# A change to a kernel

A Trainium2 kernel in raw Bass. Each change is traced through the code before it is run; then its result is given, and at the end why.

## The inputs

From the reference program:

~~~python
D_MODEL = 1024
BATCH = 1
SEQ = 256
DEPTH = 2
GRID_W = 64
CTX_LEN = 256
HEAD_DIM = 64
N_Q_HEADS = 8
N_KV_HEADS = 2
Q_PER_KV = N_Q_HEADS // N_KV_HEADS
ATTN_WIDTH = N_Q_HEADS * HEAD_DIM
KV_WIDTH = N_KV_HEADS * HEAD_DIM
N_FOURIER_GROUPS = 8
FOURIER_GROUP_DIM = 64
FOURIER_WIDTH = N_FOURIER_GROUPS * FOURIER_GROUP_DIM
MIX_WIDTH = ATTN_WIDTH + FOURIER_WIDTH
IN_WIDTH = ATTN_WIDTH + 2 * KV_WIDTH + FOURIER_WIDTH
WINDOW = 128
BLOCK = 128
FFN_HIDDEN = -(-8 * D_MODEL // (3 * 256)) * 256
ROPE_THETA = 10000.0
ROPE_PAIRS_PER_AXIS = HEAD_DIM // 4
RMS_EPS = 1e-6
N_MOD = 6
NEG_INF = -1e30
CHUNK = 64
D_RWKV = D_MODEL // 2
RWKV_HEAD = 64
RWKV_HEADS = D_RWKV // RWKV_HEAD
LORA_W = 64
LORA_A = 64
LORA_V = 32
LORA_G = 160
RWKV_GN_EPS = 64e-5
D_MLSTM = D_MODEL // 2
MLSTM_HEADS = 4
MLSTM_HEAD = D_MLSTM // MLSTM_HEADS
CONV_W = 4
MLSTM_NORM_EPS = 1e-5
D_FF = ((8 * D_MODEL // 3 + 255) // 256) * 256
NORM_EPS = 1e-6
HALF = 0.5
N_GATE = 2 * D_MODEL
def setup_inputs(seed=0):
    out = dict(first_inputs(seed))
    for name, value in second_inputs(seed + 1).items():
        if name != "x":
            out[name + "_2"] = value
    return out
def setup_inputs(seed=0):
    import zlib
    import numpy as np
    out = dict(_drawn_inputs(seed))
    spreads = {}
    factors = {'sink': 8.0,
     'rw_w_up_2': 4.106,
     'rw_a0_2': 3.311,
     'rw_k_k_2': 4.796,
     'rw_k_a_2': 2.863,
     'rw_gn_w_2': 3.502,
     'rw_gn_b_2': 7.171,
     'vres_bias_2': 62.32,
     'ml_conv_b_2': 8.0,
     'ml_i_bias_2': 64.0,
     'ml_norm_w_2': 3.248,
     'vres_down_2': 8.0,
     'vres_up_2': 8.0,
     'ffn2_norm_2': 3.263}
    for name, (base, spread) in spreads.items():
        noise = np.random.default_rng([zlib.crc32(name.encode()), seed]).standard_normal(out[name].shape)
        drawn = base * np.exp(spread * noise) if base else spread * noise
        out[name] = __import__('jax').numpy.asarray(drawn.astype(out[name].dtype))
    for name, factor in factors.items():
        out[name] = (out[name] * factor).astype(out[name].dtype)
    return out
~~~

## The kernel

This version passes the check below. Parts that the changes do not touch are left out, as marked.

~~~python
from contextlib import ExitStack
import numpy as np
import concourse.bass as bass
from concourse import mybir
F32 = mybir.dt.float32
F32R = mybir.dt.float32r
ALU = mybir.AluOpType
ACT = mybir.ActivationFunctionType
AX_X = mybir.AxisListType.X
P = 128
D = 1024
T = 256
KD = D // P
# ... lines 14 to 18 left out
QT = 4
# ... lines 20 to 35 left out
BATCHES = [0, ADA_FIRST, ADA_FIRST + ADA_STEP0, ADA_FIRST + 2 * ADA_STEP0, ADA_FIRST + 2 * ADA_STEP0 + ADA_STEP1,
           LAYERS * NMOD // 2]
PAIRS = 8
# ... lines 39 to 127 left out
class Steps:
    def __init__(self, names):
        self.place = {n: i + 1 for i, n in enumerate(names)}
        self.count = len(names)
    def at(self, name, rnd):
        return rnd * self.count + self.place[name]
def program(nc, wa, wd, c1_in, c2_in, vec_in, small_in, four_in, x_in, ctx_in, out):
    with ExitStack() as ctx:
        def sb(name, *shape, dtype=F32):
            return ctx.enter_context(nc.sbuf_tensor(name, [P, *shape], dtype))
        def sem(name):
            return ctx.enter_context(nc.semaphore(name))
        ring_a = sb("ring_a", 2, 2, KD, P)
# ... lines 141 to 154 left out
        negsink = sb("negsink", LAYERS * 8)
        ada_rows = sb("ada_rows", 2, 2 * P)
        vfirst = sb("vfirst", QT, T)
        h_parts = sb("h_parts", KD, 2, T, dtype=F32R)
        h_hi, h_lo = h_parts[:, :, 0, :], h_parts[:, :, 1, :]
# ... lines 160 to 165 stand in the diff
        SPLIT = 3 * 2 * 2 * KD * P + 2 * 2 * T
        def four_tiles(v):
            return v.rearrange("p k c -> p (k c)").rearrange("p (j t) -> p j t", t=T)
        yb_hi, yb_lo = four_tiles(w_lo[:, 1, 0]), four_tiles(w_lo[:, 0, 0])
        ya_hi, ya_lo = four_tiles(d_hi[:, 0]), four_tiles(d_lo[:, 0])
        ps = ctx.enter_context(nc.psum_tensor("ps", [P, 8, 512], F32))
# ... lines 172 to 189 left out
        mixin = h2
# ... lines 191 to 239 left out
        rows4 = work[0:4, rows_at:rows_at + 3 * T].rearrange("p (a b) -> p a b", b=T)
        row_m, row_f, row_g = (rows4[:, i, :] for i in range(3))
        ya, yb = gg, bhc
        inv_norm = tmp[0:8, 3, :]
        umix = work[:, 6 * QT * T:8 * QT * T].rearrange("p (a b) -> p a b", b=T)
# ... lines 245 to 250 stand in the diff
        vec_loaded, c2_loaded, const_loaded, small_loaded, out_stored = (
            sem(n) for n in ("vec_loaded", "c2_loaded", "const_loaded", "small_loaded", "out_stored"))
        cs_zero, cs_ready, ada_early, ada_row, ada_turned, ada_free, gain_ready = (
            sem(n) for n in ("cs_zero", "cs_ready", "ada_early", "ada_row", "ada_turned", "ada_free", "gain_ready"))
        onto_scaled, onto_part = sem("onto_scaled"), sem("onto_part")
        norm_sq, norm_sum, norm_part, norm_tok, norm_rt, norm_rstd, norm_all, norm_scaled, norm_out = (
            sem(n) for n in ("norm_sq", "norm_sum", "norm_part", "norm_tok", "norm_rt", "norm_rstd", "norm_all",
                             "norm_scaled", "norm_out"))
        proj_ready, proj_free = sem("proj_ready"), sem("proj_free")
        hi_a, hi_d, v_ready, hh_ready, hl_ready = (
            sem(n) for n in ("hi_a", "hi_d", "v_ready", "hh_ready", "hl_ready"))
        hl_tail, h_whole = sem("hl_tail"), sem("h_whole")
        final_part = sem("final_part")
        dn_bank, h2_lat = sem("dn_bank"), sem("h2_lat")
        gu_done, dn_done, sg_ready, hid_mul, hid_rounded, hid_ready, ffn_out = (
            sem(n) for n in ("gu_done", "dn_done", "sg_ready", "hid_mul", "hid_rounded", "hid_ready", "ffn_out"))
        gate_summed, up_summed = sem("gate_summed"), sem("up_summed")
        resid = sem("resid")
        rope_rot, rope_sin, rope_cos, rope_out = (sem(n) for n in ("rope_rot", "rope_sin", "rope_cos", "rope_out"))
        fo_dft, fo_fu, fo_ch, fo_fm, fo_w, fo_out = (
            sem(n) for n in ("fo_dft", "fo_fu", "fo_ch", "fo_fm", "fo_w", "fo_out"))
        at_sc, at_win, at_mx, at_nm, at_exp, at_snk, at_den, at_rd, at_pn, at_tr, at_pt, at_pv, at_o = (
            sem(f"at_{n}") for n in ("sc", "win", "mx", "nm", "exp", "snk", "den", "rd", "pn", "tr", "pt", "pv", "o"))
        z_zero, kab, z_diff = sem("z_zero"), sem("kab"), sem("z_diff")
        rw_v, rw_a, rw_p, vres_v, vres_a, vres_p, lev_v, lev_a, lev_p, lev_g, ch_v, ch_a, ch_p = (
            sem(n) for n in ("rw_v", "rw_a", "rw_p", "vres_v", "vres_a", "vres_p", "lev_v", "lev_a", "lev_p", "lev_g",
                             "ch_v", "ch_a", "ch_p"))
        ml_v, ml_a, ml_p = (sem(n) for n in ("ml_v", "ml_a", "ml_p"))
        mh_arg, mh_s, mh_em, mh_nd, mh_am, mh_pm, mh_ee, mh_ems, mh_dn, mh_abs, mh_rc, mh_h = (
            sem(f"mh_{n}") for n in ("arg", "s", "em", "nd", "am", "pm", "ee", "ems", "dn", "abs", "rc", "h"))
        t_hi_ready, t_half, t_even, t_done, t_free = (
            sem(n) for n in ("t_hi_ready", "t_half", "t_even", "t_done", "t_free"))
        br_part, br_free = (sem(n) for n in ("br_part", "br_free"))
        b_hi, b_half, b_even, b_done, u_hi, u_lo = (
            sem(n) for n in ("b_hi", "b_half", "b_even", "b_done", "u_hi", "u_lo"))
        yb_h, yb_l, ya_part, ya_h, ya_l = (sem(n) for n in ("yb_h", "yb_l", "ya_part", "ya_h", "ya_l"))
# ... lines 287 to 314 left out
        split_id = {key: i for i, key in enumerate(k for k in order if k[0] in ("pre_ffn", "ffn1", "mix", "ffn2"))}
# ... lines 316 to 320 left out
        for i, key in enumerate(order):
# ... lines 322 to 332 left out
        for name, count in ada_parts:
            ada_from[name] = n
            n += count
# ... lines 336 to 341 left out
        for l in range(LAYERS):
            stages += [ada_stage(f"B{l}"), (f"proj1{l}", A_B1[l], PROJ1, None), ada_stage(f"L{l}")]
            stages.append((f"out1{l}", A_B1[l] + PROJ1, OUT1, None))
# ... lines 345 to 354 left out
        chunk0, n = {}, 0
        for name, _, count, _ in stages:
            chunk0[name] = n
            n += count - thirds.get(name, 0)
        tile0, first0, n, m = {}, {}, 0, 0
# ... lines 360 to 370 stand in the diff
            return batch_of(ada_from[f"L{l}"] + which * ADA_STEP0)
        def ada_chunk(g):
            name = [m for m, _ in ada_parts if ada_from[m] <= g][-1]
            i = g - ada_from[name]
            return chunk0[f"ada{name}"] + i - ((i + 1) // 3 if f"ada{name}" in thirds else 0)
# ... lines 376 to 413 left out
        def token_cols(l, which):
            return slice(which * T, which * T + T)
        block = ctx.enter_context(nc.Block())
        @block.sync
        def _(sp):
            def load_a(c, slot, src, wait=True):
                if wait:
                    sp.wait_ge(a_used, c - 1)
                sp.dma_start(ring_a[:, slot].rearrange("p a b c -> p (a b c)"), src).then_inc(a_loaded[slot], 16)
# ... lines 423 to 430 left out
            def load_thirds(name, first, count):
                c0, n0 = chunk0[name], in_thirds[name]
# ... lines 433 to 442 left out
                for i in range(3 * thirds[name], count):
                    c = c0 + i - thirds[name]
                    load_a(c, c % 2, wa[first + i])
            for name, first, count, call in stages:
                c0 = chunk0[name]
                if name in in_thirds:
                    load_thirds(name, first, count)
                    continue
                if call is None:
# ... lines 452 to 459 left out
                    pairs = (count - i) // 2
# ... lines 461 to 465 left out
                    if (count - i) % 2:
                        load_a(c0 + count - 1, (c0 + count - 1) % 2, wa[first + count - 1])
# ... lines 468 to 485 left out
            for i in range(PIECES):
                k = slice(i * KD // PIECES, (i + 1) * KD // PIECES)
# ... lines 488 to 491 left out
        def _(pool):
            def rest_h(key):
                sid = split_id[key]
                for k in range(KD if sid < SHARED else POOL_REST):
# ... lines 496 to 498 left out
                    nc.gpsimd.tensor_tensor(h_lo[:, k, :], nsq[:, k, :], h_hi[:, k, :].bitcast(F32), ALU.subtract)\
# ... lines 500 to 503 left out
            pool.wait_ge(fo_out, 3 * QT)
            nc.gpsimd.memset(z[:, :, 0:1], 0.0).then_inc(z_zero, 1)
            for l in range(LAYERS):
# ... lines 507 to 509 left out
                def rest_t(t, i=None):
                    n, c = l * NT2 + t, chunk0[f"proj2{l}"] + t // 2
                    wait(pool, t_hi_ready, n + 1, i, 4)
                    for part in range(2):
                        k = slice(part * KD // 2, (part + 1) * KD // 2)
                        done = t_half if part == 0 else a_used if last_of_chunk(t) else t_even
                        nc.gpsimd.tensor_tensor(t_lo[:, t % 2, k], ring_a[:, c % 2, t % 2, k],
                                                t_hi[:, t % 2, k].bitcast(F32), ALU.subtract).then_inc(done, 1)
# ... lines 518 to 525 left out
                for e in range(NB):
                    slot, c = (e + 1) % 2, chunk0[f"br{l}"] + e // 2
                    pool.wait_ge(b_hi, l * NB + e + 1)
                    for part in range(2):
                        k = slice(part * KD // 2, (part + 1) * KD // 2)
                        done = b_half if part == 0 else a_used if e % 2 else b_even
                        nc.gpsimd.tensor_tensor(t_lo[:, slot, k], ring_a[:, c % 2, e % 2, k],
                                                t_hi[:, slot, k].bitcast(F32), ALU.subtract).then_inc(done, 1)
                rest_h(("ffn2", l, 0))
        @block.scalar
        def _(act):
# ... lines 537 to 544 left out
            def norm(key, src, call=None, ready=None, onto=None, first=None, also=None, summed=None, between=None):
# ... lines 546 to 551 left out
                for i in range(PIECES):
                    k = slice(i * KD // PIECES, (i + 1) * KD // PIECES)
# ... lines 554 to 574 left out
            def norm_squares(src, onto=None, pieces=range(PIECES)):
                for i in pieces:
                    k = slice(i * KD // PIECES, (i + 1) * KD // PIECES)
# ... lines 578 to 582 left out
            def norm_rows(key):
                act.wait_ge(norm_sum, n_id[key] + 1)
                nc.scalar.copy(nrt[:, :], ps[:, norm_bank(key), 0:T]).then_inc(norm_part, 1)
# ... lines 586 to 592 left out
            def round_a(call, f, i=None, parts=range(2)):
                c, t = chunk0[f"ffn{call}"] + f, call * FT + f
                n = 16 * (c // 2 + 1)
                act.wait_ge(a_loaded[c % 2], n if i is None else i * 16 + n)
                wait(act, gu_done, t - 1, i)
                for part in parts:
                    nc.scalar.copy(w_hi[:, f % 2, part], ring_a[:, c % 2, part]).then_inc(hi_a, 1)
            def round_d(call, f, i=None):
# ... lines 601 to 604 left out
                nc.scalar.copy(d_hi[:, f % 2], ring_d[:, d % 2]).then_inc(hi_d, 1)
            def round_h(sid, modulated=None, ks=range(KD)):
                for k in ks:
                    act.wait_ge(v_ready, sid * KD + k + 1)
                    if modulated is None:
                        nc.scalar.copy(h_hi[:, k, :], nsq[:, k, :]).then_inc(hh_ready, 1)
                    else:
# ... lines 612 to 614 left out
                        nc.scalar.activation(h_hi[:, k, :], hn[:, k, :], ACT.Identity, scale=gains(k), bias=shift(k))\
# ... lines 616 to 647 left out
            def tile_ready(stage, i):
                if i % 2:
                    act.wait_ge(a_used, chunk0[stage] + i // 2 + 1)
                else:
                    act.wait_ge(proj_ready, first0[stage] + i // 2 + 1)
            def empty(stage, i, dst, cols=slice(0, T)):
                tile_ready(stage, i)
                src = ps[:, 4 + (tile0[stage] + i) % 2, cols]
                if len(dst.shape) == 3:
                    src = src.rearrange("p (a b) -> p a b", b=P)
                nc.scalar.copy(dst, src).then_inc(proj_free, 1)
            def fourier(call, l, which):
                for j in range(QT):
                    act.wait_ge(fo_dft, call * QT + j + 1)
                    nc.scalar.copy(fu[:, j, :], ps[:, j, :]).then_inc(fo_fu, 1)
                for j in range(QT):
                    act.wait_ge(fo_ch, call * QT + j + 1)
                    nc.scalar.copy(fm[:, j, :], ps[:, j, 0:T]).then_inc(fo_fm, 1)
                for j in range(QT):
                    act.wait_ge(fo_w, call * QT + j + 1)
                    nc.scalar.copy(mixin[:, QT + j, token_cols(l, which)], ps[:, j, T:2 * T]).then_inc(fo_out, 1)
            def attention(call, l, which):
# ... lines 670 to 681 left out
                def turned(w, kv):
# ... lines 683 to 685 left out
                        act.wait_ge(at_pv, g - 1)
                    nc.scalar.copy(pt[:, u % 2, 0:n_keys // P, :],
                                   ps[:, 2 + u % 2, 0:n_keys].rearrange("p (a b) -> p a b", b=P)).then_inc(at_pt, 1)
                def out_pair(w):
                    blk, j = w // 4, w % 4
# ... lines 691 to 696 stand in the diff
                            exps(w, kv)
                        for kv in range(2):
                            sinks(w, kv)
                    if 1 <= w <= PAIRS:
                        for kv in range(2):
# ... lines 702 to 709 stand in the diff
                    act.wait_ge(ada_early, early_chunk(last) + 1)
                elif third_chunk(last) is not None:
                    act.wait_ge(third_used, third_chunk(last) + 1)
                else:
                    act.wait_ge(a_used, ada_chunk(last) + 1)
                nc.scalar.copy(ada_rows[:, u, :], ps[:, 4 + u, 0:T]).then_inc(ada_row, 1)
# ... lines 716 to 727 left out
            fcall = acall = 0
            for l in range(LAYERS):
# ... lines 730 to 751 left out
                def empty_k(i):
                    tile_ready(stage, i)
                    bank = 4 + (tile0[stage] + i) % 2
                    nc.scalar.copy(raw[:, 0, 0:T], ps[:, bank, 0:T])
                    nc.scalar.copy(kall[:, T:2 * T], ps[:, bank, T:2 * T]).then_inc(proj_free, 1)
                def empty_q(i, j):
                    empty(stage, i, raw[:, 1 + j, 0:n_q], slice(0, n_q))
                def empty_u(i, j):
                    empty(stage, i, u_tok[:, 0:n_blk, j * P:(j + 1) * P], slice(0, n_blk * P))
                if l == 0:
# ... lines 762 to 764 left out
                    empty(stage, 1 + QT, v_tok, slice(0, 2 * T))
                    for j in range(QT):
                        empty_u(2 + QT + j, j)
                else:
# ... lines 769 to 788 left out
                    empty(stage, 9, v_tok, slice(0, 2 * T))
                for which in ([0, 1] if l == 0 else [0]):
                    fourier(fcall, l, which)
                    attention(acall, l, which)
                    fcall += 1
                    acall += 1
                acc = ps[:, 0:4, :].rearrange("p a (b t) -> p (a b) t", t=T)
# ... lines 796 to 802 stand in the diff
                            nc.scalar.activation(warm[:, at:at + 1], const("one"), ACT.Sqrt)
                        act.wait_ge(proj_free, tile0[f"out1{l}"] + j + 1)
                        norm_squares(lat, None, [j // 2])
                if l == 0:
                    def empty_c(*js):
                        for j in js:
                            empty("out1c", j, other[:, j, :])
                    def round_c(ks):
                        round_h(split_id[("pre_ffn", 0, 0)], modulated(0), ks)
# ... lines 812 to 828 left out
                    act.wait_ge(a_used, chunk0["ffn0"])
                    def beside_lat(f):
                        if f == 2:
                            act.wait_ge(norm_out, n_id[("pre_ffn", 0, 0)] + 1)
                            act.wait_ge(proj_free, tile0["out1c"] + KD)
# ... lines 834 to 847 left out
                    def beside_ctx(f):
                        if f == 2:
                            act.wait_ge(norm_out, n_id[("pre_ffn", 0, 1)] + 1)
                            act.wait_ge(ffn_out, 1)
                            norm_squares(lat)
# ... lines 853 to 880 left out
            for l in range(LAYERS):
# ... lines 882 to 885 left out
                c0 = chunk0[f"proj2{l}"]
                def round_t(t, i=None):
                    n, c = l * NT2 + t, c0 + t // 2
                    if t % 2 == 0:
                        wait(act, a_loaded[c % 2], 16 * (c // 2 + 1), i, 16)
                    wait(act, t_done, n - 1, i, 4)
                    nc.scalar.copy(t_hi[:, t % 2], ring_a[:, c % 2, t % 2]).then_inc(t_hi_ready, 1)
# ... lines 893 to 913 left out
                def empty_value(t):
                    act.wait_ge(t_done, l * NT2 + t + 1)
                    nc.scalar.copy(vraw[t - MV], ps[:, 4 + t % 2, 0:T]).then_inc(t_free, 1)
# ... lines 917 to 926 left out
                def round_b(e):
                    c = chunk0[f"br{l}"] + e // 2
                    if e % 2 == 0:
                        act.wait_ge(a_loaded[c % 2], 16 * (c // 2 + 1))
# ... lines 931 to 934 left out
                    nc.scalar.copy(t_hi[:, (e + 1) % 2], ring_a[:, c % 2, e % 2]).then_inc(b_hi, 1)
# ... lines 936 to 959 left out
                nc.scalar.copy(gg, ps[:, 6:8, :].rearrange("p a (b t) -> p (a b) t", t=T)).then_inc(rw_a, 1)
# ... lines 961 to 976 left out
                def to_tokens(dst, banks):
                    src = ps[:, banks:banks + 2, :].rearrange("p b (u c) -> p (b u) c", c=P)
                    d = units(dst).rearrange("p (u o) c -> p u o c", o=2)
                    for odd in range(2):
                        for h in range(2):
                            ins = nc.scalar.copy(d[h * 64:h * 64 + 64, :, odd, :],
                                                 src[odd * 64:odd * 64 + 64, :, h * 64:h * 64 + 64])
                    return ins
                def empties(first, last):
                    for t in range(first, last + 1):
# ... lines 987 to 1017 left out
                def empty_head(h):
                    t = gates_at("head", h)[0]
                    act.wait_ge(t_done, l * NT2 + t + 1)
                    nc.scalar.copy(gate_a[:, h, :], ps[:, gate_bank(t), 0:T]).then_inc(t_free, 1)
# ... lines 1022 to 1054 left out
                for c in range(NC_):
# ... lines 1056 to 1062 left out
                    nc.scalar.copy(yb_hi[:, c, :], yb[:, c, :]).then_inc(yb_h, 1)
# ... lines 1064 to 1070 left out
                for i in range(2):
                    js = slice(2 * i, 2 * i + 2)
                    act.wait_ge(ya_part, 2 * l + i + 1)
                    nc.scalar.copy(ya_hi[:, js, :], ya[:, js, :]).then_inc(ya_h, 1)
                for n in range(KD):
# ... lines 1076 to 1078 left out
                    nc.scalar.copy(h_hi[:, n, :], umix[:, n, :]).then_inc(u_hi, 1)
# ... lines 1080 to 1091 left out
        def _(dve):
# ... lines 1093 to 1101 left out
            def ada(b):
                u, first, n = b % 2, BATCHES[b], BATCHES[b + 1] - BATCHES[b]
                dve.wait_ge(ada_turned, b + 1)
                tiles = slice(2 * first, 2 * (first + n))
# ... lines 1106 to 1123 left out
            def onto_pieces(key, src, gains, dst, onto, steps=range(PIECES + 1)):
                m, step = onto_id[key], KD // PIECES
                for i in steps:
# ... lines 1127 to 1131 left out
                    if i:
                        ks = slice((i - 1) * step, i * step)
                        dve.wait_ge(onto_scaled, PIECES * m + i)
                        nc.vector.tensor_tensor(onto[:, ks, :], onto[:, ks, :], dst[:, ks, :], ALU.add)\
                            .then_inc(onto_part if i < PIECES else norm_out, 1)
            def normalised(key, src, ks=range(KD)):
                for k in ks:
                    nc.vector.tensor_tensor(hn[:, k, :], src[:, k, :], rstd_of(key), ALU.mult).then_inc(v_ready, 1)
            def norm(key, src, gains, dst, shifted=False, onto=None, halfway=None):
                n = n_id[key]
                if n_two.get(key):
# ... lines 1143 to 1159 left out
            def rest_a(call, f, i=None, out1=None):
                c, t = chunk0[f"ffn{call}"] + f, call * FT + f
                for part in range(2):
                    if part and out1 is not None:
                        dve.wait_ge(a_used, out1)
                    n = 2 * t + part + 1
                    dve.wait_ge(hi_a, n if i is None else i * 4 + n)
                    ins = nc.vector.tensor_tensor(w_lo[:, f % 2, part], ring_a[:, c % 2, part],
                                                  w_hi[:, f % 2, part].bitcast(F32), ALU.subtract)
                ins.then_inc(a_used, 1)
            def rest_d(call, f, i=None):
                d = call * FT + f
                wait(dve, hi_d, d + 1, i)
                nc.vector.tensor_tensor(d_lo[:, f % 2], ring_d[:, d % 2], d_hi[:, f % 2].bitcast(F32), ALU.subtract)\
                    .then_inc(d_used, 1)
            def rest_h(key):
                sid = split_id[key]
                for k in range(POOL_REST, KD):
                    dve.wait_ge(hh_ready, sid * KD + k + 1)
                    nc.vector.tensor_tensor(h_lo[:, k, :], nsq[:, k, :], h_hi[:, k, :].bitcast(F32), ALU.subtract)\
# ... lines 1180 to 1202 left out
            def ffn(call, beside=None):
# ... lines 1204 to 1206 left out
                def tile(f, i=None):
# ... lines 1208 to 1225 left out
                    nc.vector.tensor_tensor(hid_lo[:, f % 2, :], hid[:, f % 2, :], hid_hi[:, f % 2, :].bitcast(F32),
                                            ALU.subtract).then_inc(hid_ready, 1)
# ... lines 1228 to 1245 left out
            def attention(call, l, which):
# ... lines 1247 to 1263 left out
                def normalise(w, kv):
# ... lines 1265 to 1268 left out
                        .then_inc(at_den, 1)
                    dve.wait_ge(at_den, g + 1)
                    nc.vector.reciprocal(tiny[:, r, 5:6], tiny[:, r, 4:5]).then_inc(at_rd, 1)
                    dve.wait_ge(at_rd, g + 1)
                    if g >= 2:
# ... lines 1274 to 1280 stand in the diff
                                window(w, kv)
                            maximum(w, kv)
                    if w < PAIRS:
                        normalise(w, 0)
# ... lines 1285 to 1290 stand in the diff
                    first, second = ("pre_mix", 0, 0), ("pre_mix", 0, 1)
                    inverse(first)
                    dve.wait_ge(norm_all, n_id[first] + 1)
                    for k in range(KD):
                        nc.vector.tensor_tensor(h2[:, k, 0:T], x[:, k, :], rstd_of(first), ALU.mult)\
                            .then_inc(norm_scaled, 1)
# ... lines 1297 to 1311 left out
                dve.wait_ge(rope_sin, l + 1)
                dve.wait_ge(rope_cos, l + 1)
                nc.vector.tensor_tensor(kall[:, 0:T], raw[:, 0, 0:T], rtmp[:, 0, :], ALU.add)
                nc.vector.tensor_tensor(qr, raw[:, 1:5, 0:T], rtmp[:, 1:5, :], ALU.add).then_inc(rope_out, 1)
                for which in ([0, 1] if l == 0 else [0]):
# ... lines 1317 to 1322 stand in the diff
                    for i in range(PIECES):
                        k = slice(i * KD // PIECES, (i + 1) * KD // PIECES)
                        dve.wait_ge(norm_sq, PIECES * n_id[post] + i + 1)
                        ins = nc.vector.tensor_copy(to[:, k, :], acc[:, k, :])
                    ins.then_inc(ffn_out, 1)
                    dve.wait_ge(ffn_out, post[1] + post[2] + 1)
                if l == 0:
                    norm(("post_mix", 0, 0), lat, gain_of(0, 1, 0), lat, onto=x)
# ... lines 1331 to 1334 left out
                    rest_a(0, 0, out1=chunk0["ffn0"])
# ... lines 1336 to 1354 left out
                    ins = nc.vector.tensor_copy(lat[:, 0:4, :], acc[:, 0:4, :])
                    ins = nc.vector.tensor_copy(lat[:, 4:8, :], acc[:, 4:8, :])
                    ins.then_inc(ffn_out, 1)
                    def beside_ctx(f):
# ... lines 1359 to 1361 left out
                        if f == 5:
                            dve.wait_ge(norm_all, n_id[post] + 1)
                            onto_pieces(post, lat, gain_of(0, 3, 0), lat, x, range(0, 3))
                        if f == 6:
                            onto_pieces(post, lat, gain_of(0, 3, 0), lat, x, range(3, PIECES + 1))
# ... lines 1367 to 1381 left out
                else:
                    norm(("post_mix", l, 0), lat, gain_of(l, 1, 0), hn, onto=x)
                    dve.wait_ge(norm_out, n_id[("post_mix", l, 0)] + 1)
                    ada(batch_of(ada_from[f"M{l}0"]))
                    dve.wait_ge(a_used, chunk0["ffn2"])
# ... lines 1387 to 1389 left out
                    dve.wait_ge(a_used, chunk0["ffn2"] + FT)
                    sums_out(("post_ffn", l, 0), lat)
                    norm(("post_ffn", l, 0), lat, gain_of(l, 3, 0), hn, onto=x)
# ... lines 1393 to 1404 left out
            for l in range(LAYERS):
# ... lines 1406 to 1408 left out
                def rest_t(t):
                    c = chunk0[f"proj2{l}"] + t // 2
                    dve.wait_ge(t_hi_ready, p0 + t + 1)
                    for part in range(2):
                        k = slice(part * KD // 2, (part + 1) * KD // 2)
                        done = t_half if part == 0 else a_used if last_of_chunk(t) else t_even
                        nc.vector.tensor_tensor(t_lo[:, t % 2, k], ring_a[:, c % 2, t % 2, k],
                                                t_hi[:, t % 2, k].bitcast(F32), ALU.subtract).then_inc(done, 1)
# ... lines 1417 to 1421 left out
                for t in range(MIXED):
                    rows = slice(0, P) if t != MISC else slice(0, 32)
                    zz = z[rows, t, 1:T + 1]
                    dve.wait_ge(t_free, p0 + t + 1)
                    nc.vector.tensor_tensor(diff[rows, t, :], z[rows, t, 0:T], zz, ALU.subtract).then_inc(z_diff, 1)
# ... lines 1427 to 1447 left out
                else:
                    dve.wait_ge(vres_a, 1)
                    nc.vector.tensor_tensor(e1, vfirst[:, :, :], zv, ALU.subtract).then_inc(vres_v, 1)
# ... lines 1451 to 1474 left out
                nc.vector.tensor_tensor(e0, lcum, lw, ALU.subtract).then_inc(rw_v, 1)
# ... lines 1476 to 1512 left out
                nc.vector.tensor_tensor(units(xs), eye, units(xs), ALU.subtract).then_inc(rw_v, 1)
                nc.vector.tensor_tensor(units(xt), eye, units(xt), ALU.subtract).then_inc(rw_v, 1)
# ... lines 1515 to 1538 left out
                nc.vector.tensor_tensor(row_g, row_f, row_m, ALU.subtract).then_inc(ml_v, 1)
# ... lines 1540 to 1543 left out
                nc.vector.scalar_tensor_tensor(row_g, ps[0:4, 2, 0:T], vcol(f"ib{l}", 0)[0:4], row_f,
                                               ALU.add, ALU.subtract).then_inc(ml_v, 1)
# ... lines 1546 to 1629 left out
                for c in range(NC_):
# ... lines 1631 to 1650 left out
                    nc.vector.tensor_scalar(nu[:, :, c * CHUNK:(c + 1) * CHUNK],
                                            ps[:, 1, 0:QT * HD].rearrange("p (j v) -> p j v", v=HD), -1.0, None,
                                            ALU.mult).then_inc(ch_v, 1 if c < NC_ - 1 else CV.count)
# ... lines 1654 to 1722 left out
        def _(pe):
            ones, ident = const("ones"), const("ident")
            def chunk_here(c, slot, i=None):
                n = 16 * (c // 2 + 1)
                pe.wait_ge(a_loaded[slot], n if i is None else i * 16 + n)
            pe.wait_ge(cs_ready, 1)
            def ada(g):
                b, n, third = batch_of(g), early_chunk(g), third_chunk(g)
                u, i, last = b % 2, g - BATCHES[b], BATCHES[b + 1] - 1
# ... lines 1732 to 1737 left out
                else:
                    c = ada_chunk(g)
                    chunk_here(c, c % 2)
                    tiles, done = ring_a[:, c % 2], a_used
# ... lines 1742 to 1744 left out
                for k in range(KD):
                    strip = slice(k % STRIPS * STRIP, (k % STRIPS + 1) * STRIP)
                    mm = nc.tensor.matmul(ps[strip, 4 + u, 0:T].rearrange("p (a b) -> p a b", b=P),
                                          cs[:, k, to:to + STRIP], tiles[:, :, k, :], start=(i == 0 and k < STRIPS),
                                          stop=(g == last and k >= KD - STRIPS), tile_position=(0, strip.start),
                                          skip_group_check=True)
# ... lines 1751 to 1758 left out
            def norm_sums(key, before=None):
# ... lines 1760 to 1762 left out
                for k in range(KD):
                    if before is not None and k % (KD // PIECES) == 0:
                        before(k * PIECES // KD)
                    strip = slice(k % STRIPS * STRIP, (k % STRIPS + 1) * STRIP)
# ... lines 1767 to 1788 left out
            def residual(call, ns):
                for n in ns:
# ... lines 1791 to 1797 left out
                    nc.tensor.matmul(ps[:, n // 2, n % 2 * T:n % 2 * T + T], const("twice"), x[:, n, :],
                                     start=(n % 2 == 0), stop=False, skip_group_check=True)
# ... lines 1800 to 1806 left out
            def split_product(out, parts, start, stop):
                hi, lo, to_hi, to_lo = parts
                nc.tensor.matmul(out, hi, to_hi, start=start, stop=False, skip_group_check=True)
                nc.tensor.matmul(out, hi, to_lo, start=False, stop=False, skip_group_check=True)
                return nc.tensor.matmul(out, lo, to_hi, start=False, stop=stop, skip_group_check=True)
            def high_product(out, hi, to_hi, to_lo, start):
                nc.tensor.matmul(out, hi, to_hi, start=start, stop=False, skip_group_check=True)
                nc.tensor.matmul(out, hi, to_lo, start=False, stop=False, skip_group_check=True)
            def low_product(out, lo, to_hi, stop):
                return nc.tensor.matmul(out, lo, to_hi, start=False, stop=stop, skip_group_check=True)
# ... lines 1817 to 1826 left out
            def first_gate_up(key):
                def out(part, half):
                    return ps[:, gate_up_bank(0) + part, half * T:half * T + T]
                for k in range(KD):
                    hi_here(key, k)
                    for part in range(2):
                        nc.tensor.matmul(out(part, 0), w_hi[:, 0, part, k, :], h_hi[:, k, :], start=(k == 0),
                                         stop=False, skip_group_check=True)
                        nc.tensor.matmul(out(part, 1), w_lo[:, 0, part, k, :], h_hi[:, k, :], start=False,
                                         stop=False, skip_group_check=True)
                for k in range(KD):
                    split_here(key, k)
                    for part in range(2):
                        mm = nc.tensor.matmul(out(part, 1), w_hi[:, 0, part, k, :], h_lo[:, k, :], start=False,
                                              stop=(k == KD - 1), skip_group_check=True)
                return mm
            def wide_gate_up(key, f):
                if f == 0:
                    return first_gate_up(key)
                for k in range(KD):
                    for part in range(2):
                        out = ps[:, gate_up_bank(f) + part, :].rearrange("p (a t) -> p a t", t=T)
                        nc.tensor.matmul(out, w_hi[:, f % 2, part, k, :], h_parts[:, k], start=(k == 0), stop=False,
                                         skip_group_check=True)
                        mm = nc.tensor.matmul(out[:, 1, :], w_lo[:, f % 2, part, k, :], h_hi[:, k, :], start=False,
                                              stop=(k == KD - 1), skip_group_check=True)
                return mm
            def ffn(call, key, beside=None, last=()):
                c0, d0 = chunk0[f"ffn{call}"], call * FT
                def gate_up(f, i=None):
                    c, t = c0 + f, d0 + f
                    wait(pe, a_used, c + 1, i)
# ... lines 1859 to 1870 left out
                    for k in range(KD):
                        if f == 0:
                            split_here(key, k)
                        for part in range(2):
                            mm = split_product(ps[:, 4 + f % 2, part * T:part * T + T],
                                               (w_hi[:, f % 2, part, k, :], w_lo[:, f % 2, part, k, :],
                                                h_hi[:, k, :], h_lo[:, k, :]),
# ... lines 1878 to 1892 left out
                residual(call, last)
# ... lines 1894 to 1907 left out
            def tile_done(mm, stage, i):
                mm.then_inc(a_used if i % 2 else proj_ready, 1)
            def project(stage, i, h, cols, mixed=None, halfway=None):
                p, slot = tile0[stage] + i, (chunk0[stage] + i // 2) % 2
                if i % 2 == 0:
                    chunk_here(chunk0[stage] + i // 2, slot)
                if p >= 2:
                    pe.wait_ge(proj_free, p - 1)
                for k in range(KD):
                    if k == KD // 2 and halfway is not None:
                        halfway()
                    if mixed is not None and k < KD - 1:
                        l, which = mixed
                        pe.wait_ge(h2_part if which else h2_lat, l * which * (KD - 1) + k + 1)
                    elif mixed is not None:
                        pe.wait_ge(norm_out, n_id[("pre_mix", *mixed)] + 1)
                    mm = nc.tensor.matmul(ps[:, 4 + p % 2, 0:cols.stop - cols.start], ring_a[:, slot, i % 2, k, :],
                                          h[:, k, cols], start=(k == 0), stop=(k == KD - 1))
                tile_done(mm, stage, i)
            def project_tokens(stage, i, h, blocks, halfway=None):
                p, slot = tile0[stage] + i, (chunk0[stage] + i // 2) % 2
                if i % 2 == 0:
                    chunk_here(chunk0[stage] + i // 2, slot)
                if p >= 2:
                    pe.wait_ge(proj_free, p - 1)
                for b in range(blocks):
                    if b == blocks // 2 and halfway is not None:
                        halfway()
                    for k in range(KD):
# ... lines 1937 to 1942 stand in the diff
                pe.wait_ge(rope_sin, l + 1)
                if call:
                    pe.wait_ge(fo_out, call * QT)
                if which:
                    pe.wait_ge(at_pt, (call) * 16)
# ... lines 1948 to 1962 left out
            def attention(call, l, which):
                n_keys = 2 * T if which == 0 else T
                keys = kall if which == 0 else kall[:, T:2 * T]
                pe.wait_ge(fo_out, (call + 1) * QT)
                pe.wait_ge(rope_out, l + 1)
                def scores(w):
                    blk, j = w // 4, w % 4
                    pe.wait_ge(at_exp, call * 16 + 2 * w)
                    for kv in range(2):
                        half = slice(kv * HD, kv * HD + HD)
# ... lines 1973 to 1986 left out
                def values(w):
                    pe.wait_ge(at_pt, call * 16 + 2 * w + 2)
                    if call * 8 + w >= 2:
                        pe.wait_ge(at_o, call * 8 + w - 1)
                    nb = n_keys // P
                    for b in range(nb):
                        for kv in range(2):
                            half = slice(kv * HD, kv * HD + HD)
# ... lines 1995 to 1999 left out
                for w in range(PAIRS + 1):
                    if w:
                        turn(w - 1)
                    if w < PAIRS:
# ... lines 2004 to 2007 left out
                    if w + 1 < PAIRS:
# ... lines 2009 to 2026 left out
            fcall = 0
            for l in range(LAYERS):
# ... lines 2029 to 2032 left out
                def turn_heads():
                    pe.wait_ge(proj_free, tile0[stage] + (5, 9)[l])
# ... lines 2035 to 2039 left out
                if l == 0:
                    project(stage, 0, h2, slice(0, 2 * T), mixed=(0, 1))
                    for i in range(1, QT + 1):
                        project(stage, i, h2, slice(0, n_q))
# ... lines 2044 to 2048 left out
                else:
                    post, pre = ("post_ffn", 0, 1), ("pre_mix", 1, 1)
                    project(stage, 0, h2, slice(0, T), mixed=(1, 0))
                    project(stage, 1, h2, slice(0, T))
                    norm_sums(post)
                    project(stage, 2, h2, slice(0, T), halfway=lambda: norm_tokens(post))
                    norm_spread(post)
                    project(stage, 3, h2, slice(0, T))
# ... lines 2057 to 2060 left out
                    project_tokens(stage, 6, h2, 2)
                    project_tokens(stage, 7, h2, 2)
                    project(stage, 8, h2, slice(0, 2 * T), mixed=(1, 1))
                    project_tokens(stage, 9, h2, 4, halfway=turn_heads)
                for which in ([0, 1] if l == 0 else [0]):
                    fourier(fcall, l, which)
# ... lines 2067 to 2076 stand in the diff
                    out_c(0, lambda: norm_sums(post))
                    norm_tokens(post)
                    out_c(1, lambda: norm_spread(post))
                    out_c(2)
                    out_c(3)
                    norm_sums(pre)
# ... lines 2083 to 2086 left out
                    pe.wait_ge(proj_free, tile0["out1c"] + KD)
# ... lines 2088 to 2096 left out
                else:
                    norm(("post_mix", l, 0))
                    g0, g1 = fill(f"M{l}0")
                    pe.wait_ge(proj_free, tile0[f"out1{l}"] + KD)
# ... lines 2101 to 2109 left out
            heads = [(slice(0, 64), 0), (slice(64, 128), 1)]
            for l in range(LAYERS):
# ... lines 2112 to 2114 left out
                else:
                    norm_residual(("ffn1", l, 0), 5, [(), (), (), ()], (0,), (1,), (2, 3, 4))
                    ffn(5, ("ffn1", l, 0), last=(5, 6, 7))
                norm(("mix", l, 0))
                p0, c0 = l * NT2, chunk0[f"proj2{l}"]
                def tile_here(t, part, i=None):
                    if part == 0:
                        wait(pe, t_half, p0 + t + 1, i, 4)
                    elif last_of_chunk(t):
                        wait(pe, a_used, c0 + t // 2 + 1, i, 2)
                    else:
                        wait(pe, t_even, l * ((NT2 - 1) // 2) + t // 2 + 1, i, 2)
                def first_tile(out):
                    for k in range(KD):
# ... lines 2129 to 2131 left out
                        nc.tensor.matmul(out, t_hi[:, 0, k, :], h_hi[:, k, :], start=(k == 0), stop=False,
                                         skip_group_check=True)
                        nc.tensor.matmul(out, t_lo[:, 0, k, :], h_hi[:, k, :], start=False, stop=False,
                                         skip_group_check=True)
                    for k in range(KD):
                        split_here(("mix", l, 0), k)
                        mm = nc.tensor.matmul(out, t_hi[:, 0, k, :], h_lo[:, k, :], start=False, stop=(k == KD - 1),
                                              skip_group_check=True)
                    return mm
                def tile(t, i=None, bank=4):
# ... lines 2142 to 2146 left out
                    for k in range(KD):
                        high_product(ps[:, bank + t % 2, 0:T], t_hi[:, t % 2, k, :], h_hi[:, k, :], h_lo[:, k, :],
                                     start=(k == 0))
                    for k in range(KD):
                        if k % (KD // 2) == 0:
                            tile_here(t, k // (KD // 2), i)
                        mm = low_product(ps[:, bank + t % 2, 0:T], t_lo[:, t % 2, k, :], h_hi[:, k, :],
# ... lines 2154 to 2165 left out
                half = lambda j: slice(j % 2 * T, j % 2 * T + T)
                cols = lambda j: slice(j * P, j * P + P)
# ... lines 2168 to 2277 left out
                def front(h):
# ... lines 2279 to 2283 left out
                    for b in range(2):
                        c = slice(0, T) if b == 0 else slice(T, T + P)
# ... lines 2286 to 2376 left out
                def rest_here(e, part):
                    if part == 0:
                        pe.wait_ge(b_half, l * NB + e + 1)
                    elif e % 2:
                        pe.wait_ge(a_used, chunk0[f"br{l}"] + e // 2 + 1)
# ... lines 2382 to 2519 left out
~~~

## The check

Each version is built for the chip and then run in the instruction-level simulator with its race detector on. The run must end, and the outputs must be finite and agree with the reference within bounds. A version can fail by a data race, a semaphore race, a deadlock, NaN or inf, wrong values, a read of memory that it has not written, or a refusal by the build. The simulator fills memory that was never written with NaN and refuses most reads of bytes that still belong to an earlier tile.

## Change 1, to the kernel above

~~~diff
--- before.py
+++ after.py
@@ -160,6 +160,12 @@
         t_hi, t_lo = (sb(n, 2, KD, P, dtype=F32R) for n in ("t_hi", "t_lo"))
         with nc.sbuf_tensor("work", [P, WORK], F32) as work:
             pass
+        OUT_HIGH, OUT_LOW = 4096, 3 * 2 * 2 * KD * P + 2 * 2 * T
+        with ExitStack() as out_parts:
+            out_parts.enter_context(nc.sbuf_tensor("out_gap0", [P, OUT_HIGH], F32))
+            o_hi = out_parts.enter_context(nc.sbuf_tensor("o_hi", [P, 2, KD, P], F32R))
+            out_parts.enter_context(nc.sbuf_tensor("out_gap1", [P, OUT_LOW - OUT_HIGH - 2 * KD * P], F32))
+            o_lo = out_parts.enter_context(nc.sbuf_tensor("o_lo", [P, 2, KD, P], F32R))
         d_hi, d_lo = (sb(n, 2, KD, P, dtype=F32R) for n in ("d_hi", "d_lo"))
         w_hi, w_lo = (sb(n, 2, 2, KD, P, dtype=F32R) for n in ("w_hi", "w_lo"))
         hid_hi, hid_lo = (sb(n, 2, T, dtype=F32R) for n in ("hid_hi", "hid_lo"))
@@ -245,6 +251,8 @@
         a_loaded = [sem("a_loaded0"), sem("a_loaded1")]
         d_loaded = [sem("d_loaded0"), sem("d_loaded1")]
         a_used, d_used = sem("a_used"), sem("d_used")
+        lat_hi, lat_lo, o_round, o_rest, out_done = (
+            sem(n) for n in ("lat_hi", "lat_lo", "o_round", "o_rest", "out_done"))
         third_loaded, third_used = sem("third_loaded"), sem("third_used")
         early_loaded = [sem(f"early_loaded{i}") for i in range(ADA_EARLY)]
         x_loaded, xc_loaded, h2_part = sem("x_loaded"), sem("xc_loaded"), sem("h2_part")
@@ -360,11 +368,14 @@
         for name, count in [("proj10", 10), ("out10", KD), ("out1c", KD), ("proj11", 10), ("out11", KD)]:
             tile0[name], first0[name] = n, m
             n += count
-            m += count // 2
+            m += count // 2 if name not in ("out10", "out11") else 0
         def ada_steps(l, which, w):
             count = (ADA_STEP0, ADA_STEP1)[l]
             first = ada_from[f"L{l}"] + which * ADA_STEP0
             return range(first + count * w // PAIRS, first + count * (w + 1) // PAIRS)
+        LAT_ORDER = [list(range(KD)), list(range(QT, KD)) + list(range(QT))]
+        def lat_written(l, k):
+            return (fo_out, (2 * l + 1) * QT) if k >= QT else (at_o, 16 * l + (5 + k if l else 8))
         def batch_of(g):
             return max(b for b, first in enumerate(BATCHES) if first <= g)
         def ada_batch(l, which):
@@ -691,6 +702,11 @@
                     act.wait_ge(at_pv, call * 16 + 2 * w + 2)
                     nc.scalar.copy(mixin[:, j, which * T + blk * P:which * T + (blk + 1) * P],
                                    ps[:, 6 + w % 2, 0:P]).then_inc(at_o, 1)
+                def lat_high(n):
+                    k = LAT_ORDER[l][n]
+                    act.wait_ge(*lat_written(l, k))
+                    nc.scalar.copy(h_hi[:, k, :], mixin[:, k, 0:T]).then_inc(lat_hi, 1)
+                highs = {w: [w] for w in range(KD)} if l == 0 else {0: [0], 1: [1], 2: [2], 3: [3], 6: [4], 7: [5], 8: [6], 9: [7]}
                 for w in range(PAIRS + 2):
                     if w < PAIRS:
                         for kv in range(2):
@@ -702,8 +718,18 @@
                             turned(w - 1, kv)
                     if w >= 2:
                         out_pair(w - 2)
+                    if which != l:
+                        for n in highs.get(w, []):
+                            lat_high(n)
                     if w == PAIRS - 1:
                         ada(ada_batch(l, which))
+                    if which != l and w >= PAIRS:
+                        round_o(l, w - PAIRS)
+            def round_o(l, j):
+                c = chunk0[f"out1{l}"] + j // 2
+                if j % 2 == 0:
+                    act.wait_ge(a_loaded[c % 2], 16 * (c // 2 + 1))
+                nc.scalar.copy(o_hi[:, j % 2], ring_a[:, c % 2, j % 2]).then_inc(o_round, 1)
             def ada(b):
                 u, last = b % 2, BATCHES[b + 1] - 1
                 if early_chunk(last) is not None:
@@ -796,7 +822,10 @@
                 lat, other = mix[:, :, 0:T], mix[:, :, T:2 * T]
                 modulated = lambda which: (gain_of(l, 2, which), shift_of(l, 3, which))
                 for j in range(KD):
-                    empty(f"out1{l}", j, lat[:, j, :])
+                    act.wait_ge(out_done, l * KD + j + 1)
+                    nc.scalar.copy(lat[:, j, :], ps[:, 4 + (tile0[f"out1{l}"] + j) % 2, 0:T]).then_inc(proj_free, 1)
+                    if j + 2 < KD:
+                        round_o(l, j + 2)
                     if j % 2:
                         if j == 1:
                             at = n_id[("post_mix", l, 0)]
@@ -1274,7 +1303,15 @@
                         dve.wait_ge(at_tr, g - 1)
                     nc.vector.tensor_scalar(pn[:, r, 0:n_keys], probs[:, r, 0:n_keys], tiny[:, r, 5:6], None,
                                             ALU.mult).then_inc(at_pn, 1)
+                def lat_low(n):
+                    k = LAT_ORDER[l][n]
+                    dve.wait_ge(lat_hi, l * KD + n + 1)
+                    nc.vector.tensor_tensor(h_lo[:, k, :], mixin[:, k, 0:T], h_hi[:, k, :].bitcast(F32), ALU.subtract)\
+                        .then_inc(lat_lo, 1)
+                alongside = KD if l == 0 else QT
                 for w in range(PAIRS + 1):
+                    if which != l and 1 <= w <= alongside:
+                        lat_low(w - 1)
                     if w < PAIRS:
                         for kv in range(2):
                             if which == 0:
@@ -1285,6 +1322,18 @@
                         normalise(w, 1)
                     else:
                         ada(ada_batch(l, which))
+                if which != l:
+                    rest_o(l, 0)
+                    for n in range(alongside, KD):
+                        lat_low(n)
+                    rest_o(l, 1)
+            def rest_o(l, j):
+                c = chunk0[f"out1{l}"] + j // 2
+                dve.wait_ge(o_round, l * KD + j + 1)
+                if j % 2:
+                    dve.wait_ge(a_used, c)
+                nc.vector.tensor_tensor(o_lo[:, j % 2], ring_a[:, c % 2, j % 2], o_hi[:, j % 2].bitcast(F32),
+                                        ALU.subtract).then_inc(a_used if j % 2 else o_rest, 1)
             acall = 0
             for l in range(LAYERS):
                 if l == 0:
@@ -1317,6 +1366,8 @@
                     attention(acall, l, which)
                     acall += 1
                 gains(l + 2, [(0, 1), (0, 2), (0, 3), (1, 0)] if l == 0 else [(1, 1), (1, 2)])
+                for j in range(2, KD):
+                    rest_o(l, j)
                 acc = ps[:, 0:4, :].rearrange("p a (b t) -> p (a b) t", t=T)
                 lat, other = mix[:, :, 0:T], mix[:, :, T:2 * T]
                 def sums_out(post, to):
@@ -1937,6 +1988,35 @@
                         mm = nc.tensor.matmul(ps[:, 4 + p % 2, b * P:(b + 1) * P], h[:, k, b * P:(b + 1) * P],
                                               ring_a[:, slot, i % 2, k, :], start=(k == 0), stop=(k == KD - 1))
                 tile_done(mm, stage, i)
+            def split_out(l, j):
+                c, p = chunk0[f"out1{l}"] + j // 2, tile0[f"out1{l}"] + j
+                out, hi, lo = ps[:, 4 + p % 2, 0:T], o_hi[:, j % 2], o_lo[:, j % 2]
+                ks = LAT_ORDER[l]
+                def low_weight(last):
+                    if j % 2:
+                        pe.wait_ge(a_used, c + 1)
+                    else:
+                        pe.wait_ge(o_rest, (l * KD + j) // 2 + 1)
+                    for k in ks:
+                        mm = nc.tensor.matmul(out, lo[:, k, :], h_hi[:, k, :], start=False, stop=(last and k == ks[-1]),
+                                              skip_group_check=True)
+                    return mm
+                pe.wait_ge(proj_free, p - 1)
+                pe.wait_ge(o_round, l * KD + j + 1)
+                for n, k in enumerate(ks):
+                    if j == 0:
+                        pe.wait_ge(lat_hi, l * KD + n + 1)
+                    nc.tensor.matmul(out, hi[:, k, :], h_hi[:, k, :], start=(n == 0), stop=False, skip_group_check=True)
+                if j == 0:
+                    low_weight(False)
+                for n, k in enumerate(ks):
+                    if j == 0:
+                        pe.wait_ge(lat_lo, l * KD + n + 1)
+                    mm = nc.tensor.matmul(out, hi[:, k, :], h_lo[:, k, :], start=False, stop=(j == 0 and k == ks[-1]),
+                                          skip_group_check=True)
+                if j:
+                    mm = low_weight(True)
+                mm.then_inc(out_done, 1)
             def fourier(call, l, which):
                 wait_u = tile0[f"proj1{l}"] + 10
                 pe.wait_ge(proj_free, wait_u)
@@ -2067,10 +2147,10 @@
                     attention(fcall, l, which)
                     fcall += 1
                 pe.wait_ge(ada_free, ada_batch(l, 1 - l) + 1)
-                pe.wait_ge(at_o, fcall * 8)
-                for i in range(KD):
-                    project(f"out1{l}", i, mixin, slice(0, T))
+                for j in range(KD):
+                    split_out(l, j)
                 if l == 0:
+                    pe.wait_ge(at_o, fcall * 8)
                     def out_c(i, halfway=None):
                         project("out1c", i, mixin, slice(T, 2 * T), halfway=halfway)
                     post, pre = ("post_mix", 0, 0), ("pre_ffn", 0, 0)
~~~

### Trace

1. The diff by hunk.
 - SBUF: `o_hi` at float 4096 and `o_lo` at float 13312 of the `work` area, each `[2, KD, P]` F32R. The stack then closes.
 - Semaphores: `lat_hi, lat_lo, o_round, o_rest, out_done`.
 - `first0`: out10 and out11 no longer count in `proj_ready`. `LAT_ORDER` and `lat_written` are added.
 - ACT attention: `lat_high` into `h_hi`, and `round_o(l, 0/1)` at w = 8, 9.
 - ACT drain: waits `out_done`, copies banks 4/5, then `round_o(j+2)`.
 - DVE: `lat_low` into `h_lo`; `rest_o` into `o_lo`, incrementing `o_rest` or `a_used`.
 - PE: `split_out` replaces `project` for out1. The `at_o` wait moves under `l == 0`.

2. Is `mixin` complete when rounded? The gate `which != l` picks attention call 1 for l=0 and call 2 for l=1. For l=0, `lat_written` gives `fo_out >= 4` for k>=4 and `at_o >= 8` for k<4, which is all of call 0. For l=1, k>=4 needs `fo_out >= 12`, the end of fourier call 2. k=0 needs `at_o >= 21`. Tile j ends with pair w=4+j, whose count is 16+5+j. `highs` puts n=4 (k=0) at w=6, just after `out_pair(4)`, and n=7 (k=3, needs 24) at w=9, after `out_pair(7)`. No wait looks forward on ACT.

3. Can the new DVE wait close a cycle? DVE at trip w runs `lat_low(w-1)`, needing the end of ACT trip w-1. That trip needs `maximum(w-1)` from DVE trip w-1, `turn(w-2)` fed by `normalise(w-2)`, and `values(w-3)`. PE reaches those after at most scores(w-1), whose `at_exp` wait is 2(w-1), met by exps(w-2). At w=8, `lat_low(7)` needs `lat_high(7)`, which ACT issues at trip 7 before its `ada`. For l=1 only n=0..3 run alongside. DVE then does `rest_o(1,0)`, `lat_low(4..7)`, `rest_o(1,1)`, while ACT issues `lat_high(6)`, round 0, `lat_high(7)`, round 1. These chains all run forward.

4. Who releases `ring_a`? Previously PE's odd tile incremented `a_used`; now DVE does. For j=1, `dve.wait_ge(a_used, c)` demands every earlier chunk, the PE ada chunks included, before `.then_inc(a_used...)`. For j=3 it demands c0+1, its own previous increment. ACT has read both halves before `o_round`, and DVE reads half 0 before half 1, so the release covers all four reads. PE waits `a_used >= c+1` in tile 7 before out1c or a later ada can increment again. The two incrementing engines are ordered both ways.
 The loader needs only `a_used >= c-1`. The chunk for j=2 uses the other slot, freed after the last ada chunk; the chunk for j=4 needs c0+1, which `rest_o(1)` supplies.

5. Do `o_hi`/`o_lo` reuse race? First trips: ACT fills slots 0 and 1 with `o_round` = 1, 2. ACT writes slot 0 for j=2 only after `out_done >= 1`. PE tile 0 has waited `o_rest >= 1`, so DVE's read of `o_hi[0]` is over too. DVE's `rest_o(2)` waits `o_round >= 3`, which follows `out_done >= 1`, so PE has finished `o_lo[0]`. Middle, l=0 j=5: `o_round >= 6` follows `out_done >= 4`, tile 3 finished. Last, l=1 j=7: `o_round >= 16`, after `out_done >= 14`, tile 5 of the layer. `o_rest` for l=1, j=6 is (8+6)//2+1 = 8, the eighth even tile.
 The SBUF producers carry semaphore waits.

6. PSUM banks 4/5. Tile0 of out10 is 10; j=0 goes to bank 4 and waits `proj_free >= 9`; j=1 waits 10, when proj1's last tile is gone. At j=2, `proj_free >= 11` means ACT has copied tile 10. The ada use is closed by the retained `ada_free` wait. `start=(n == 0)` is on one matmul per tile, and only columns 0:T are used; no other group is open in that bank. Under the skill's PSUM page the later matmuls then add. For j=0, `low_weight(False)` does not stop, and the last `hi*h_lo` stops. The sum is hi·hi + lo·hi + hi·lo in every tile, with the same k permutation on weights and activations.

7. Does removing the `at_o` wait hurt? Call 1 (l=0) still writes context columns while `split_out` runs, but that product reads `h_hi`/`h_lo`, not `mixin`; `out_c` waits `at_o >= 16`. Banks 6/7 hold call 1's values and split_out uses 4/5. For l=1, the `lat_hi` count 16 follows `at_o >= 24`, so the removed wait is implied.

8. `proj_ready` accounting. `split_out` never increments it, and `first0` skips out10 and out11 only, so out1c starts at 5, matching proj10's five even tiles. proj11 starts at 9 after out1c's four. ACT's out1 drain no longer uses `tile_ready`.

9. `h_parts` reuse. After out1, ACT's `round_h` comes behind `out_done >= 8` (l=0), so PE's reads of `h_hi`, `h_lo` are over; Pool and DVE writers of `h_lo` follow `hh_ready`. For l=1 the previous readers were the FFN products, finished before proj11's input existed.

10. Memory overlap. d takes 0..4096, so `o_hi` at 4096..6144 is the start of `w_hi`; `w_hi`, `w_lo` end at 12288, hid parts at 13312, where `o_lo` starts. FFN's `round_a` writes of `w_hi` come after ACT's `out_done` waits, and DVE's `w_lo` does not touch `o_lo`. What attention, early-ada or thirds buffers hold at 4096..6144 and 13312..15360 is in left-out lines; nothing printed shows an overlap. The two explicit gaps indicate placement around live data, but the printed lines do not prove it.

11. Operands: F32R against F32R into F32 PSUM, 256 columns, with ACT rounding copies and DVE subtraction through `bitcast(F32)`; ACT and DVE may read and write SBUF. Printed semaphores come to roughly 135 plus a few, under the 256 on the core, of which some are reserved.

12. Weighing: no printed access is left open. The riskiest is DVE's `a_used` increment mixed with PE's, closed by `dve.wait_ge(a_used, c)` and PE's `wait_ge(a_used, c + 1)`. The residual risk is the hidden tenants of the two `o_` ranges. The forecast is a pass.

Verdict before the run: it passes the check (chance of passing: 75 in 100).

### Result

The version passed the check. It also gave the right result on a Trainium2 chip.

## Why change 1 passed

A near version deadlocked:

~~~text
DeadlockException: Deadlock detected!
simulate(): machine quiescent with 21 timeline(s) still parked — deadlock:
  The program has branches, so an instruction said to be still to come may never run.
  Core 0: ACT is stuck at I-2325 (TensorCopy, kernel.py:708
~~~

From that version to this one:

~~~diff
--- before.py
+++ after.py
@@ -376,5 +376,5 @@
         LAT_ORDER = [list(range(KD)), list(range(QT, KD)) + list(range(QT))]
         def lat_written(l, k):
-            return (fo_out, (3 * l + 1) * QT) if k >= QT else (at_o, 16 * l + (5 + k if l else 8))
+            return (fo_out, (2 * l + 1) * QT) if k >= QT else (at_o, 16 * l + (5 + k if l else 8))
         def batch_of(g):
             return max(b for b, first in enumerate(BATCHES) if first <= g)
~~~

`lat_high` makes ACT wait on counts that ACT itself raises, so one count too high stops its queue for good. Each `fourier` call adds `QT` = 4 to `fo_out`, and there are three calls: two in layer 0 and one in layer 1. `lat_written` asks for `(2 * l + 1) * QT`: 4 for l=0, and 12 for l=1. ACT issues `fourier` before `attention`, so 12 increments precede the layer-1 wait in its own queue.

The near version's `(3 * l + 1) * QT` also gives 4 for l=0 but 16 for l=1, a count nothing reaches. The message reports ACT stuck at a TensorCopy. By the hunk's numbering, its line is the copy to `h_hi` in `lat_high`, behind `act.wait_ge(*lat_written(l, k))`. The trip is likely the first of layer 1, k=4 at w=0.

The `at_o` side fits too. Tile k needs 21 + k, and `highs` issues k=0 to 3 at w=6 to 9, each right after `out_pair(w - 2)` has issued increment 21 + k. The rule that decides is that a wait must not ask for more than the increments able to precede it. It comes from the code's counts, and the message agrees.

The trace in hindsight. The forecast was right. Step 2 decided it: `fo_out >= 12` is the end of fourier call 2, and `at_o >= 21` follows `out_pair(4)`, so "No wait looks forward on ACT" holds. Step 3's PE order within a trip and step 9's earlier readers of `h_parts` rested partly on left-out lines. Step 10 left open who else uses floats 4096 to 6144 and 13312 to 15360; the simulator pass and the correct chip result show no harm there in those runs. Step 12 named the mixed `a_used` increments as the riskiest place, while the near version broke at the `fo_out` count that step 2 had checked.

To carry over. When a change adds a per-layer wait target on a cumulative semaphore, compute it for every layer and compare it with the increments issued before the wait, above all when the waiting engine is the one that increments. A wrong formula can agree at layer 0.
